# A change to a kernel

A Trainium2 kernel in raw Bass. Each change is traced through the code before it is run; then its result is given, and at the end why.

## The inputs

From the reference program:

~~~python
D_MODEL = 1024
BATCH = 1
SEQ = 512
DEPTH = 1
CHUNK = 64
Q_BLOCK = 128
SB_HEADS = 8
SB_HD = 64
SB_DIM = SB_HEADS * SB_HD
ML_HEADS = 4
ML_HD = 128
ML_DIM = ML_HEADS * ML_HD
CONV_W = 4
MEM_LEN = 256
MEM_HEADS = 4
MEM_HD = 128
MEM_DIM = MEM_HEADS * MEM_HD
N_BRANCH = 3
N_KEYS = 128
N_EXPERTS = N_KEYS * N_KEYS
PEER_HEADS = 8
PEER_QDIM = 256
PEER_HALF = PEER_QDIM // 2
PEER_TOPK = 16
PEER_BLOCK = 128
EPS = 1e-6
IN_COLS = 3 * SB_DIM + 3 * ML_DIM + 2 * ML_HEADS + ML_DIM + MEM_DIM + N_BRANCH * D_MODEL
kernel_name = "hybrid_stickbreak_mlstm_memxattn_peer"
_drawn_inputs = setup_inputs
def setup_inputs(seed: int = 0) -> dict:
    key = jax.random.key(seed)
    ks = jax.random.split(key, 26)
    def nrm(k, shape, scale):
        return jax.random.normal(k, shape, jnp.float32) * scale
    L = DEPTH
    return {
        "x": nrm(ks[0], (BATCH, SEQ, D_MODEL), 1.0),
        "mem": nrm(ks[1], (BATCH, MEM_LEN, D_MODEL), 1.0),
        "g_mix": 1.0 + nrm(ks[2], (L, D_MODEL), 0.1),
        "w_in": nrm(ks[3], (L, D_MODEL, IN_COLS), D_MODEL ** -0.5),
        "b_igate": nrm(ks[4], (L, ML_HEADS), 0.1),
        "b_fgate": 3.0 + nrm(ks[5], (L, ML_HEADS), 0.5),
        "conv_w": nrm(ks[6], (L, CONV_W, 2 * ML_DIM), 0.5),
        "conv_b": nrm(ks[7], (L, 2 * ML_DIM), 0.02),
        "ml_norm_g": 1.0 + nrm(ks[8], (L, ML_HD), 0.1),
        "mem_norm_g": 1.0 + nrm(ks[9], (L, D_MODEL), 0.1),
        "w_mem_kv": nrm(ks[10], (L, D_MODEL, 2 * MEM_DIM), D_MODEL ** -0.5),
        "q_norm_g": 1.0 + nrm(ks[11], (L, MEM_HD), 0.1),
        "k_norm_g": 1.0 + nrm(ks[12], (L, MEM_HD), 0.1),
        "w_sb_o": nrm(ks[13], (L, SB_DIM, D_MODEL), SB_DIM ** -0.5),
        "w_ml_o": nrm(ks[14], (L, ML_DIM, D_MODEL), ML_DIM ** -0.5),
        "w_mem_o": nrm(ks[15], (L, MEM_DIM, D_MODEL), MEM_DIM ** -0.5),
        "b_gate": nrm(ks[16], (L, N_BRANCH * D_MODEL), 0.1),
        "w_out": nrm(ks[17], (L, D_MODEL, D_MODEL), D_MODEL ** -0.5),
        "g_ffn": 1.0 + nrm(ks[18], (L, D_MODEL), 0.1),
        "w_peer_q": nrm(ks[19], (L, D_MODEL, PEER_HEADS * PEER_QDIM), D_MODEL ** -0.5),
        "peer_k1": nrm(ks[20], (L, PEER_HEADS, N_KEYS, PEER_HALF), PEER_HALF ** -0.5),
        "peer_k2": nrm(ks[21], (L, PEER_HEADS, N_KEYS, PEER_HALF), PEER_HALF ** -0.5),
        "peer_u": nrm(ks[22], (L, N_EXPERTS, D_MODEL), D_MODEL ** -0.5),
        "peer_v": nrm(ks[23], (L, N_EXPERTS, D_MODEL), 0.5),
    }
def setup_inputs(seed=0):
    import zlib
    import numpy as np
    out = dict(_drawn_inputs(seed))
    spreads = {}
    factors = {'b_igate': 64.0, 'conv_b': 3.348, 'q_norm_g': 3.16, 'k_norm_g': 3.259}
    for name, (base, spread) in spreads.items():
        noise = np.random.default_rng([zlib.crc32(name.encode()), seed]).standard_normal(out[name].shape)
        drawn = base * np.exp(spread * noise) if base else spread * noise
        out[name] = __import__('jax').numpy.asarray(drawn.astype(out[name].dtype))
    for name, factor in factors.items():
        out[name] = (out[name] * factor).astype(out[name].dtype)
    return out
~~~

## The kernel

This version passes the check below. Parts that the changes do not touch are left out, as marked.

~~~python
from contextlib import ExitStack
import concourse.bass as bass
import numpy as np
from concourse import mybir
F32 = mybir.dt.float32
F32R = mybir.dt.float32r
BF16 = mybir.dt.bfloat16
U32 = mybir.dt.uint32
ALU = mybir.AluOpType
ACT = mybir.ActivationFunctionType
AX = mybir.AxisListType
P = 128
T = 512
TT = T // P
D = 1024
KD = D // P
MEM = 256
MT = MEM // P
SBH, SBD = 8, 64
MLH = 4
NH = 4
HD = 128
BANK = 512
CAUSAL_AT = [0, 512, 1024, 896]
CAUSAL = 1280
EPS = 1e-6
HD_SCALE = HD ** -0.5
# ... lines 28 to 41 left out
PAIRS = SBH // 2
MASKED = -1.0e30
EARLY = (N_GATE + 8, N_GATE + 12, N_GATE + 16)
SPREAD = 128.0
KEEP = 1.0 - 1.0 / SPREAD
I_T, I_IF, I_N, I_KV, I_G, I_BR, I_OUT, I_PQ = 4, 20, 21, 37, 41, 65, 77, 85
# ... lines 48 to 78 left out
C_MIX, C_MEM, C_FFN, C_BGATE, C_CONVW, C_CONVB, C_MLG, C_QG, C_KG, NCOLS = 0, 8, 16, 24, 48, 80, 88, 89, 90, 91
def at_least(eng, sem, value):
    if isinstance(value, int) and value <= 0:
        return
    eng.wait_ge(sem, value)
def build(nc, A, out, gates_dram, pre_dram, acts_dram):
    ctx = ExitStack()
    with ctx:
        def sb(name, cols, dt=F32, rows=P):
            return ctx.enter_context(nc.sbuf_tensor(name, [rows, cols], dt))
        def sem(name):
            return ctx.enter_context(nc.semaphore(name))
# ... lines 91 to 105 left out
        def carve(name, at, size, dt=F32):
            assert at + size <= STORE, (name, at + size)
            with ExitStack() as held:
                if at:
                    held.enter_context(nc.sbuf_tensor("before_" + name, [P, at], F32))
                place[name] = held.enter_context(nc.sbuf_tensor(name, [P, size], dt))
            return place[name][:, :]
        def carve_r(name, at, size):
            return carve(name, at, size, F32R)
        xs = carve("xs", 0, 4096)
        mems = carve("mems", 4096, 2048)
        xT_r = carve_r("xT_r", 6144, 8192)
        w_raw = carve("w_raw", 14336, 4096)
        w_r = carve_r("w_r", 18432, 4096)
# ... lines 120 to 135 stand in the diff
        mask = carve("mask", 50960, P)
        ident_bf = carve("ident_bf", 51088, P, BF16)
# ... lines 138 to 144 stand in the diff
        mem_k = carve("mem_k", 3072, 1024)
# ... lines 146 to 159 stand in the diff
        h_scaled = carve("h_scaled", 22528, 4096)
        junk = carve("junk", 43008, 1024)
        g_row = carve("g_row", 44032, 1024)
        g_line = carve("g_line", 45072, 1024)
        w_x = carve_r("w_x", 46096, 4096)
        u_raw = [carve(f"uraw{s}", at, 1024) for s, at in enumerate((12288, 13312, 22528, 23552))]
        u_pairs = [carve_r(f"u_r{s}", at, 2048) for s, at in enumerate((24576, 36864, 18432, 20480))]
# ... lines 167 to 199 left out
        wy4 = w_y.rearrange("p (s w c) -> p s w c", s=2, w=2)
# ... lines 201 to 204 left out
        x_scaled = projT[:, 0:4096].rearrange("p (n t) -> p n t", t=256)
        mem_scaled = projT[:, 0:2048].rearrange("p (k t) -> p k t", t=MEM)
# ... lines 207 to 213 stand in the diff
        mem_v3 = mem_v.rearrange("p (t c) -> p t c", c=512)
        mem_qT3 = mem_qT.rearrange("p (h t) -> p h t", t=T)
        mem_kT3 = mem_kT.rearrange("p (h t) -> p h t", t=MEM)
        y_ml4 = y_ml.rearrange("p (t h c) -> p t h c", t=TT, c=HD)
        y_ml3 = y_ml.rearrange("p (t c) -> p t c", c=512)
        yT = [y.rearrange("p (g t) -> p g t", t=T) for y in (y_sbT, y_mlT, y_memT)]
        gate_s3 = gate_s.rearrange("p (s c) -> p s c", c=2 * T)
        conv_out = work[:, 0:1024].rearrange("p (s t) -> p s t", t=T)
        lk = [work[:, 0:CAUSAL], work[:, CAUSAL:2 * CAUSAL]]
# ... lines 223 to 228 stand in the diff
            return rows[0:4, n * T:(n + 1) * T]
        r_abs, r_f, r_lf, r_b, r_a, r_max, r_m, r_zero = (row(n) for n in range(8))
        r_all3 = r_all.rearrange("p (h t) -> p h t", t=T)
        S_X, S_Q, S_K, S_ML, S_H = 0, 6, 22, 30, 46
# ... lines 233 to 264 left out
        ps = ctx.enter_context(nc.psum_tensor("ps", [P, 8 * BANK], F32))
# ... lines 266 to 284 left out
        const_set, const_made = sem("const_set"), sem("const_made")
# ... lines 286 to 291 left out
        squared, rooted = sem("squared"), sem("rooted")
        turned, xT_hi, xT_out, memT_hi, memT_out = (
            sem("turned"), sem("xT_hi"), sem("xT_out"), sem("memT_hi"), sem("memT_out"))
        act_step, dve_step = sem("act_step"), sem("dve_step")
# ... lines 296 to 301 left out
        proj_out, n_out, pq_out, h_out, out_tile = sem("proj_out"), sem("n_out"), sem("pq_out"), sem("h_out"), sem("out_tile")
        pre_out, sig_done, br_used, gated = sem("pre_out"), sem("sig_done"), sem("br_used"), sem("gated")
# ... lines 304 to 323 stand in the diff
            sem("mpT_out"), sem("my_done"), sem("my_out"))
        h_rooted, h_normed, hT_done, hT_hi, hT_out = (
# ... lines 326 to 355 left out
        def _(pool):
            pool.memset(ident[:, :], 0.0).then_inc(const_set, 1)
# ... lines 358 to 364 stand in the diff
                               pattern=[[-1, P]], channel_multiplier=1).then_inc(const_made, 1)
            pool.affine_select(out=neg_tri[:, :], in_=neg_tri[:, :], compare_op=ALU.is_ge, fill=0.0, base=0,
                               pattern=[[-1, P]], channel_multiplier=1).then_inc(const_made, 1)
            pool.affine_select(out=mask, in_=mask, compare_op=ALU.is_gt, fill=MASKED, base=0,
                               pattern=[[1, P]], channel_multiplier=-1).then_inc(const_made, 1)
            pool.iota(iota_top[:, :], pattern=[[1, TOPK]], base=0, channel_multiplier=0,
# ... lines 371 to 377 left out
            def low_ws(base, count):
                def four(o, m):
                    for q in range(m):
# ... lines 381 to 383 left out
                        pool.tensor_tensor(wr4[:, n % 2, 1, :], raw3[:, n % 4, :], wr4[:, n % 2, 0, :].bitcast(F32),
                                           ALU.subtract).then_inc(w_lo_ready, 1)
# ... lines 386 to 390 left out
            def low_one(n):
                pool.tensor_tensor(slot_of(n)[:, 1, :], raw3[:, n % 4, :], slot_of(n)[:, 0, :].bitcast(F32),
                                   ALU.subtract).then_inc(w_lo_ready, 1)
# ... lines 394 to 399 left out
            for n in range(2, 6):
                pool.wait_ge(w_hi_ready, n)
                at_least(pool, item_done, n - 3)
                low_one(n)
            low_ws(6, I_IF - 5)
            low_ws(I_IF + 2, I_KV - 1 - I_IF)
# ... lines 406 to 414 stand in the diff
                pool.wait_ge(w_hi_ready, n)
                if n >= I_PQ + 2:
                    pool.wait_ge(item_done, n - 3)
                s_ = slot_of(n)
                pool.tensor_tensor(s_[:, 1, :], raw3[:, n % 4, :], s_[:, 0, :].bitcast(F32),
                                   ALU.subtract).then_inc(w_lo_ready, 1)
# ... lines 421 to 424 left out
            for n in range(N_TOP):
                pool.wait_ge(u_hi, n + 1)
                pool.tensor_tensor(u2[n % 4][:, 1, :], u_raw[n % 4], u2[n % 4][:, 0, :].bitcast(F32),
                                   ALU.subtract).then_inc(u_lo, 1)
        @block.sync
        def _(sp):
# ... lines 431 to 448 left out
            sp.dma_start(wf_raw.rearrange("p (k c) -> p k c", c=MLH),
                         A["w"][weights_of(I_IF) + 1].rearrange("p (k c) -> p k c", c=P)[:, :, 0:MLH]).then_inc(if_in, 16)
# ... lines 451 to 463 left out
            sp.wait_ge(rows_made, 1)
            sp.dma_start(acts_dram[0, 0:4, :], r_max).then_inc(row_out, 16)
            loaded = I_KV - 1
            for m in range(24):
# ... lines 468 to 474 left out
                if m == 20:
                    sp.wait_ge(s_ready, MLH)
# ... lines 477 to 590 left out
        def _(pe):
# ... lines 592 to 726 left out
            def gate_item(m):
                at_least(pe, pre_out, m - (m == GATE_ASIDE))
# ... lines 729 to 731 left out
                n_item(V_AT[j], V_AT[j] % 2, j, 4, mr4, MT)
                gate_item(j)
# ... lines 734 to 740 stand in the diff
                        at = (i * TT + t) * 4
                        ins = turn(bank(6)[:, at:at + 4], r[:, t * P:(t + 1) * P], 4)
                ins.then_inc(cols_turned, 1)
            def causal(s, kt, q0=None):
                q0 = kt if q0 is None else q0
                at = s * 3 * BANK + CAUSAL_AT[kt] + (q0 - kt) * P
                return ps[:, at:at + T - q0 * P]
            def part(buf, kt, q0=None, q1=TT):
                q0 = kt if q0 is None else q0
                return buf[:, CAUSAL_AT[kt] + (q0 - kt) * P:CAUSAL_AT[kt] + (q1 - kt) * P]
# ... lines 751 to 774 left out
            def sb_values(p):
# ... lines 776 to 781 left out
                ins.then_inc(y_done, 1)
# ... lines 783 to 794 left out
            pe.wait_ge(cols_out, 1)
            sb_values(PAIRS - 1)
            gate_item(16)
            def ml_scores(h):
                at_least(pe, num_out, h - 1)
                pe.wait_ge(ml_split_lo, 2 * h + 2)
                for w, (key, query) in enumerate(((4 + h, h), (12 + h, 8 + h))):
                    for kt in range(TT):
                        ins = pe.matmul(causal(h % 2, kt), projR3[:, key, kt * P:(kt + 1) * P],
                                        projR3[:, query, kt * P:T], start=w == 0 and kt != 3, stop=w == 1,
# ... lines 805 to 816 stand in the diff
                ml_scores(h + 1)
                gate_item(17 + h)
# ... lines 819 to 821 left out
            pe.wait_ge(qk_normed, 2)
            pe.wait_ge(num_out, MLH)
# ... lines 824 to 834 left out
            def mem_scores(h):
                at_least(pe, mexp_ready, h - 1)
                for t in range(TT):
                    at = (h % 2) * 2 * BANK + t * MEM
# ... lines 839 to 844 left out
            def turn_ml():
                pe.wait_ge(ml_normed, 2)
                for h in range(MLH):
# ... lines 848 to 850 left out
                    ins.then_inc(mlT_done, 1)
# ... lines 852 to 871 left out
            def branch(b):
                pe.wait_ge(y_hi, b + 1)
                for i in range(4):
                    n, b0 = I_BR + i, 2 * i
                    if isinstance(b, int) and b == 0:
                        pe.wait_ge(*((mlT_out, 2), (mlT_out, MLH), (mpT_out, NH), (my_out, NH))[i])
                    else:
                        pe.wait_ge(br_used, b * 8 + (2 * i - 6))
                    for w in range(2):
# ... lines 881 to 886 left out
                        for e in range(2):
                            for k in range(4):
                                at = (w * 4 + k) * T
# ... lines 890 to 1022 left out
            def gate_group(g, s):
                pe.wait_ge(oh_ready, g + 1)
                at_least(pe, gate_out, g if s % 4 == 0 else g - 2)
                for q in range(GT):
                    for w in range(2):
                        at = (2 + 2 * (s % 4 % 3)) * BANK + q * P
# ... lines 1029 to 1070 left out
        def _(act):
# ... lines 1072 to 1087 left out
            def high_w(n, q, back=2):
# ... lines 1089 to 1092 left out
                act.activation(slot_of(n)[:, 0, :], raw3[:, q, :], ACT.Copy, scale=KEEP).then_inc(w_hi_ready, 1)
            def high_x(k, side):
                act.wait_ge(turned, side * KD + k // 2 * 2 + 2)
                act.activation(side_of(xr4[:, 0], k, side), x_part(k, side), ACT.Copy,
                               scale=cols[:, C_MIX + k:C_MIX + k + 1]).then_inc(xT_hi, 1)
# ... lines 1098 to 1101 left out
            act.activation(wr4[:, 1, 0, :], raw3[:, 1, :], ACT.Copy, scale=KEEP).then_inc(w_one_hi, 1)
# ... lines 1103 to 1108 left out
            act.wait_ge(squared, 1)
            act.activation(roots[:, 0:TT], sums[:, 0:TT], ACT.Sqrt, bias=eps_col[:, :],
                           scale=1.0 / D).then_inc(rooted, 1)
            high_w(3, 3, back=4)
            def mem_high(k):
                act.wait_ge(turned, 2 * KD + k + 2)
                for i in (k, k + 1):
                    act.activation(mr4[:, 0, i, :], mem_part(i), ACT.Copy,
                                   scale=cols[:, C_MEM + i:C_MEM + i + 1]).then_inc(memT_hi, 1)
                for i in (k, k + 1):
                    act.wait_ge(memT_hi, i + 1)
                    act.activation(mem_scaled[:, i, :], mr4[:, 0, i, :].bitcast(F32), ACT.Copy,
                                   scale=SPREAD - 1.0).then_inc(mem_far, 1)
# ... lines 1122 to 1128 left out
            act.activation(roots[:, TT:S_Q], sums[:, TT:S_Q], ACT.Sqrt, bias=eps_col[:, :],
                           scale=1.0 / D).then_inc(rooted, 1)
# ... lines 1131 to 1136 left out
            for n in range(7, I_IF + 3):
                if n == I_IF:
                    act.wait_ge(if_in, 32)
                    act.wait_ge(w_in[I_IF % 4], (I_IF // 4 + 1) * 16)
                    link(act.activation(raw3[:, I_IF % 4, :].rearrange("p (k c) -> p k c", c=P)[:, :, 32:32 + MLH],
                                        wf_raw.rearrange("p (k c) -> p k c", c=MLH), ACT.Copy))
                high_w(n, n % 4)
                if n in SILU_BEHIND:
                    silu(SILU_BEHIND[n])
            act.wait_ge(if_rows, 1)
# ... lines 1147 to 1153 stand in the diff
                    if n > I_N + 2:
                        high_w(n, n % 4)
                    if (b, j) in SILU_AFTER:
# ... lines 1157 to 1165 stand in the diff
                return ps[:, s * 3 * BANK:s * 3 * BANK + CAUSAL]
            def ln_pair(p):
                act.wait_ge(z_ready, p + 1)
                link(act.activation(lk[0], region(0), ACT.Abs))
                for h in range(2):
# ... lines 1171 to 1173 left out
                    act.activation(lk[h], lk[h], ACT.Ln, bias=1.0).then_inc(ln_ready, 1)
            def hi_part(h):
                act.wait_ge(keep_ready, h + 1)
                act.activation(lkr[0][h % 2], lk[h % 2], ACT.Copy).then_inc(keep_hi, 1)
            def exp_part(h):
                act.wait_ge(suffix_done, h + 1)
                at_least(act, y_done, h // 2)
                act.activation(aw[h % 2], region(h % 2), ACT.Exp).then_inc(a_ready, 1)
            def high_ws(*ns):
                for n in ns:
                    high_w(n, n % 4)
# ... lines 1185 to 1190 stand in the diff
                ln_pair(p)
                n = I_G + GATES_IN_KV + 3 * p + 2
                hi_part(2 * p)
                hi_part(2 * p + 1)
                high_ws(n, n + 1)
                exp_part(2 * p)
                exp_part(2 * p + 1)
# ... lines 1198 to 1221 stand in the diff
            act.activation(y_r[:, 0:2048], y_sbT, ACT.Copy, scale=1.0 / SPREAD).then_inc(y_hi, 1)
            high_ws(I_G + 23)
            def mem_exp(h):
                act.wait_ge(mmax_ready, h + 1)
                at_least(act, mpT_done, h - 1)
                for t in range(TT):
                    at = (h % 2) * 2 * BANK + t * MEM
                    d = 8 + (h % 2) * 4 + t
                    ins = act.activation(probs[h % 2][:, t * MEM:(t + 1) * MEM], ps[:, at:at + MEM], ACT.Exp,
                                         bias=den[:, (h % 2) * 4 + t:(h % 2) * 4 + t + 1], accum_out=den[:, d:d + 1])
# ... lines 1232 to 1235 left out
            for h in range(NH):
                act.wait_ge(mpT_done, h + 1)
                at_least(act, my_done, h - 1)
                act.activation(probsT[:, h % 2, :, :], bank(4, 2).rearrange("p (m t) -> p m t", t=T),
                               ACT.Copy).then_inc(mpT_out, 1)
                if h + 2 < NH:
                    mem_exp(h + 2)
                elif h == 2:
                    for q in range(MLH):
                        act.wait_ge(mlT_done, q + 1)
                        act.activation(yT[1][:, q, :], bank(q), ACT.Copy,
                                       scale=cols[:, C_MLG:C_MLG + 1]).then_inc(mlT_out, 1)
            high_ws(I_G + 25)
            act.wait_ge(mlT_out, MLH)
            act.activation(y_r[:, 4096:6144], y_mlT, ACT.Copy, scale=1.0 / SPREAD).then_inc(y_hi, 1)
# ... lines 1251 to 1253 left out
            act.activation(y_r[:, 8192:10240], y_memT, ACT.Copy, scale=1.0 / SPREAD).then_inc(y_hi, 1)
# ... lines 1255 to 1261 left out
            def merged_hi(q):
                act.wait_ge(br_used, 18 + 2 * q)
                act.activation(merged_r[:, q * D:(q + 1) * D], bank(2 * q, 2), ACT.Copy,
                               scale=1.0 / SPREAD).then_inc(m_hi, 1)
# ... lines 1266 to 1292 left out
            def root_h(t):
                c_ = slice(S_H + t, S_H + t + 1)
                link(square_h(1, t))
                act.activation(roots[:, c_], sums[:, c_], ACT.Sqrt, bias=sums[:, S_H + 8 + t:S_H + 9 + t],
                               scale=1.0 / (D * SPREAD * SPREAD)).then_inc(h_rooted, 1)
            def scale_h(t):
                act.wait_ge(h_factors, t + 2)
                for b in range(2):
                    half = slice(b * BANK, (b + 1) * BANK)
                    act.activation(hs3[:, t, half], hs3[:, t, half], ACT.Copy,
                                   scale=rstd[:, S_H + t:S_H + t + 1]).then_inc(h_scaled_act, 1)
# ... lines 1304 to 1375 left out
            def prepare(n, s):
# ... lines 1377 to 1380 left out
                act.activation(w2[:, s, 0, :], wf[:, s % 2, :], ACT.Copy, scale=1.0 / SPREAD).then_inc(w_hi, 1)
# ... lines 1382 to 1395 left out
        def _(dve):
# ... lines 1397 to 1402 left out
            dve.tensor_tensor(rest_r, neg_ones[:, :], neg_tri[:, :], ALU.subtract).then_inc(sb_consts, 1)
            def low_w(n):
                dve.wait_ge(w_hi_ready, max(n, 1))
                at_least(dve, item_done, n - 1)
                dve.tensor_tensor(wr4[:, n % 2, 1, :], raw3[:, n % 4, :], wr4[:, n % 2, 0, :].bitcast(F32),
                                  ALU.subtract).then_inc(w_lo_dve, 1)
# ... lines 1409 to 1412 left out
            dve.scalar_tensor_tensor(out=sb_v[:, 0:D], in0=xs3[:, 0, :], scalar=1.0, in1=xs3[:, 0, :],
                                     op0=ALU.mult, op1=ALU.mult, accum_out=sums[:, 0:1]).then_inc(squared, 1)
            dve.wait_ge(w_in[0], 16)
            dve.tensor_scalar(wr4[:, 0, 0, :], raw3[:, 0, :], KEEP, None, ALU.mult).then_inc(w_hi_ready, 1)
            low_w(0)
            def x_low(k, side):
# ... lines 1419 to 1421 left out
                dve.scalar_tensor_tensor(out=side_of(xr4[:, 1], k, side), in0=x_part(k, side), scalar=key_cols[:, k:k + 1],
                                         in1=x_scaled[:, n, :], op0=ALU.mult, op1=ALU.subtract).then_inc(xT_out, 1)
            def mem_low(k):
                dve.wait_ge(mem_far, k + 1)
                dve.scalar_tensor_tensor(out=mr4[:, 1, k, :], in0=mem_part(k), scalar=key_cols[:, KD + k:KD + k + 1],
                                         in1=mem_scaled[:, k, :], op0=ALU.mult, op1=ALU.subtract).then_inc(memT_out, 1)
# ... lines 1428 to 1430 left out
            dve.tensor_tensor(wr4[:, 1, 1, :], raw3[:, 1, :], wr4[:, 1, 0, :].bitcast(F32), ALU.subtract).then_inc(w_lo_dve, 1)
            for k in range(KD):
                x_low(k, 1)
            dve.wait_ge(rooted, 1)
# ... lines 1435 to 1437 left out
            def take_keys():
                dve.wait_ge(rooted, 2)
# ... lines 1440 to 1443 left out
                                      ALU.mult).then_inc(k_out, 1)
            def square_keys():
# ... lines 1446 to 1452 stand in the diff
                dve.wait_ge(proj_out, g + 1)
                at_least(dve, silu_done, g - 1)
                x_, y_ = projT3[:, 8 + g, :], conv_out[:, g % 2, :]
                w = [cols[:, C_CONVW + g * 4 + k:C_CONVW + g * 4 + k + 1] for k in range(4)]
                link(dve.tensor_scalar(y_, x_, w[3], cols[:, C_CONVB + g:C_CONVB + g + 1], ALU.mult, ALU.add))
# ... lines 1458 to 1480 left out
                    conv(CONV_AFTER[j])
            low_w(I_IF + 1)
# ... lines 1483 to 1489 stand in the diff
            link(dve.tensor_tensor_scan(r_b, r_lf, r_zero, 0.0, ALU.add, ALU.add))
            link(dve.scalar_tensor_tensor(out=r_a, in0=r_max, scalar=bif[:, 0:1], in1=r_b,
                                          op0=ALU.add, op1=ALU.subtract))
            link(dve.tensor_tensor_scan(r_max, r_a, r_a, 0.0, ALU.max, ALU.max))
            dve.tensor_tensor(r_m, r_b, r_max, ALU.add).then_inc(rows_made, 1)
# ... lines 1495 to 1515 left out
            for m in range(3):
                take_gate(m)
                low_w(I_KV + 3 + 2 * m)
                if m == 0:
# ... lines 1520 to 1526 stand in the diff
                                  ALU.mult).then_inc(n_out, 1)
            take_gate(3)
# ... lines 1529 to 1535 stand in the diff
            def norm_k():
                k_ = mem_k.rearrange("p (g c) -> p g c", c=HD)
                dve.tensor_tensor(k_, k_, spread(rstd[:, S_K:S_ML], 8, HD), ALU.mult).then_inc(qk_normed, 1)
            def region(s):
                return ps[:, s * 3 * BANK:s * 3 * BANK + CAUSAL]
            def keep(h):
# ... lines 1542 to 1548 left out
                for k in (2, 1):
                    at = CAUSAL_AT[k] + P
# ... lines 1551 to 1555 left out
            def low_part(h):
                dve.wait_ge(keep_hi, h + 1)
                dve.tensor_tensor(lkr[1][h % 2], lk[h % 2], lkr[0][h % 2].bitcast(F32), ALU.subtract).then_inc(keep_lo, 1)
            def take_y(p):
                dve.wait_ge(y_done, p + 1)
                dve.tensor_scalar(yT[0][:, p, :], bank(6), SPREAD, None, ALU.mult).then_inc(y_out, 1)
            def decay(h):
                if h == 0:
                    dve.wait_ge(row_in, 32)
                    dve.wait_ge(cols_out, 1)
                dve.wait_ge(*((suffix_done, SBH - 1 + h) if h < 2 else (y_done, PAIRS)))
                for kt in range(TT):
                    ins = dve.tensor_scalar(ew[h][:, CAUSAL_AT[kt]:CAUSAL_AT[kt] + T - kt * P],
                                            r_all3[:, h, kt * P:T],
                                            key_cols[:, kt * 4 + h:kt * 4 + h + 1], 0.0, ALU.subtract, ALU.max)
                ins.then_inc(d_ready, 1)
            def split_low(h):
                dve.wait_ge(ml_split_hi, 2 * h + 1)
                dve.scalar_tensor_tensor(out=projR3[:, 8 + h, :], in0=projR3[:, h, :].bitcast(F32), scalar=1.0 - SPREAD,
                                         in1=projT3[:, 8 + h, :], op0=ALU.mult, op1=ALU.add).then_inc(ml_split_lo, 1)
                dve.wait_ge(ml_split_hi, 2 * h + 2)
                dve.tensor_tensor(projR3[:, 12 + h, :], projT3[:, 12 + h, :], projR3[:, 4 + h, :].bitcast(F32),
                                  ALU.subtract).then_inc(ml_split_lo, 1)
# ... lines 1579 to 1582 left out
            for p in range(PAIRS):
# ... lines 1584 to 1593 left out
                if p == PAIRS - 1:
                    dve.wait_ge(cols_turned, 1)
                    dve.tensor_copy(key_cols[:, :], bank(6)[:, 0:32]).then_inc(cols_out, 1)
                    decay(0)
                if 1 <= p < PAIRS - 1:
                    split_low(p - 1)
                take_gate(m + 2)
                if p == 0:
                    norm_q()
                elif p == 1:
                    norm_k()
# ... lines 1605 to 1636 stand in the diff
                    split_low(3)
                    take_gate(18)
            dve.wait_ge(num_out, MLH)
# ... lines 1640 to 1646 stand in the diff
            def scale_ml(half):
                y_ = y_ml[:, half * D:(half + 1) * D].rearrange("p (g c) -> p g c", c=HD)
                dve.tensor_tensor(y_, y_, spread(rstd[:, S_ML + half * 8:S_ML + half * 8 + 8], 8, HD),
                                  ALU.mult).then_inc(ml_normed, 1)
            gate_ml()
            take_gate(21)
            dve.wait_ge(ml_factors, 2)
# ... lines 1654 to 1666 left out
            def low_y(b):
                dve.wait_ge(y_hi, b + 1)
                dve.scalar_tensor_tensor(out=y_r[:, b * 4096 + 2048:(b + 1) * 4096],
                                         in0=y_r[:, b * 4096:b * 4096 + 2048].bitcast(F32), scalar=1.0 - SPREAD,
                                         in1=(y_sbT, y_mlT, y_memT)[b], op0=ALU.mult, op1=ALU.add).then_inc(y_lo, 1)
# ... lines 1672 to 1677 left out
            for h in range(NH):
# ... lines 1679 to 1685 left out
                dve.tensor_scalar(yT[2][:, h, :], bank(6), SPREAD, None, ALU.mult).then_inc(my_out, 1)
                if h + 2 < NH:
                    mem_share(h + 2)
            def gate_branch(b, i):
# ... lines 1690 to 1698 left out
                for e in range(2):
# ... lines 1700 to 1702 left out
                    dve.tensor_tensor(m_ if b == 1 else bank(g), bank(g), m_, ALU.add).then_inc(br_used, 1)
            def merged_lo(q):
                dve.wait_ge(m_hi, q + 1)
                dve.scalar_tensor_tensor(out=merged_r[:, 4096 + q * D:4096 + (q + 1) * D],
                                         in0=merged_r[:, q * D:(q + 1) * D].bitcast(F32), scalar=1.0 - SPREAD,
                                         in1=bank(2 * q, 2), op0=ALU.mult, op1=ALU.add).then_inc(m_lo, 1)
# ... lines 1709 to 1774 left out
            def top16(vals, idx, width, src, src2):
                n = len(vals)
                def at(x, g):
# ... lines 1778 to 1982 left out
~~~

## The check

Each version is built for the chip and then run in the instruction-level simulator with its race detector on. The run must end, and the outputs must be finite and agree with the reference within bounds. A version can fail by a data race, a semaphore race, a deadlock, NaN or inf, wrong values, a read of memory that it has not written, or a refusal by the build. The simulator fills memory that was never written with NaN and refuses most reads of bytes that still belong to an earlier tile. The race detector takes semaphore waits and drains, with what follows from them, as order. Queue order serves between TensorE's matmuls and transposes, except in the row-tile case below; on another engine it does not order a compute instruction's write after an earlier compute instruction's read, whatever the distance. It also counts as data races, when nothing orders them, two engines on one PSUM bank and 32-partition quadrant, reads included; two matmuls from different row tiles of one tiling mode into one bank and quadrant; and two Pool instructions in which different Q7 cores both read or both write the same 16 partitions, the cores being counted from each operand's start partition. A wait on an engine's compute instruction covers its earlier compute instructions. Most reads of SBUF or PSUM bytes last written under another tensor's name are refused, padding included.

## Change 1, to the kernel above

~~~diff
--- before.py
+++ after.py
@@ -120,16 +120,16 @@
         projT = carve("projT", 22528, 8192)
         projT_r = carve_r("projT_r", 22528, 8192)
         sb_v = carve("sb_v", 30720, 2048)
-        ml_v = carve("ml_v", 32768, TT * MLH * (HD + 1))
-        ml_o = carve("ml_o", 34832, 2048)
-        mem_q = carve("mem_q", 36880, 2048)
-        y_sbT = carve("y_sbT", 38928, 2048)
+        ml_v = carve("ml_v", 32768, TT * MLH * (HD + 2))
+        ml_o = carve("ml_o", 34848, 2048)
+        mem_q = carve("mem_q", 36896, 2048)
+        y_sbT = carve("y_sbT", 38944, 2048)
         y_mlT = carve("y_mlT", 22528, 2048)
-        y_memT = carve("y_memT", 43024, 2048)
-        rows = carve("rows", 40976, 4096)
-        wf_raw = carve("wf_raw", 50192, KD * MLH)
-        r_all = carve("r_all", 40976, 2048)
-        work = carve("work", 45072, 5120)
+        y_memT = carve("y_memT", 43040, 2048)
+        rows = carve("rows", 40992, 4096)
+        wf_raw = carve("wf_raw", 50208, KD * MLH)
+        r_all = carve("r_all", 40992, 2048)
+        work = carve("work", 45088, 5120)
         memT_r = carve_r("memT_r", 46096, 4096)
         tri_r = carve_r("tri_r", 50704, P)
         ones_r = carve_r("ones_r", 50832, P)
@@ -138,7 +138,7 @@
         mask_bf = carve("mask_bf", 51152, P, BF16)
         rest_r = carve_r("rest_r", 51216, P)
         rstd_b = carve("rstd_b", 51344, T)
-        w_y = carve_r("w_y", 36880, 4096)
+        w_y = carve_r("w_y", 36896, 4096)
         rstd_p = carve("rstd_p", 31744, T)
         mem_qT = carve("mem_qT", 0, 2048)
         mem_kT = carve("mem_kT", 2048, 1024)
@@ -146,14 +146,17 @@
         mem_v = carve("mem_v", 4096, 1024)
         qk_squares = carve("qk_squares", 0, 3072)
         lk_hi = carve_r("lk_hi", 0, 2 * CAUSAL)
-        lk_lo = carve_r("lk_lo", 45072, 2 * CAUSAL)
+        lk_lo = carve_r("lk_lo", 45088, 2 * CAUSAL)
         pre_stage = carve("pre_stage", 5120, 1024)
-        y_ml = carve("y_ml", 40976, 2048)
+        aw_r = carve_r("aw_r", 45088 + 2 * CAUSAL, 2 * CAUSAL)
+        ml_v_low = carve_r("ml_v_low", 32768, TT * MLH * (HD + 2))
+        ml_v_high = [carve_r(f"ml_v_high{t}", at, MLH * (HD + 2)) for t, at in enumerate((43040, 43560, 44080, 30720))]
+        y_ml = carve("y_ml", 40992, 2048)
         squares = carve("squares", 24576, 2048)
         mergedT = carve("mergedT", 22528, 4096)
         x_again = carve("x_again", 26624, 4096)
         y_r = carve_r("y_r", 30720, 12288)
-        gate_s = carve("gate_s", 45072, 4096)
+        gate_s = carve("gate_s", 45088, 4096)
         merged_r = carve_r("merged_r", 30720, 8192)
         h_res = carve("h_res", 0, 4096)
         hT_r = carve_r("hT_r", 4096, 8192)
@@ -207,7 +210,8 @@
         qryT3 = qryT.rearrange("p (g t) -> p g t", t=T)
         keysT3 = keysT.rearrange("p (g k) -> p g k", k=NKEYS)
         sb_v3 = sb_v.rearrange("p (t c) -> p t c", c=512)
-        ml_v4 = ml_v.rearrange("p (t h c) -> p t h c", t=TT, c=HD + 1)
+        ml_v4 = ml_v.rearrange("p (t h c) -> p t h c", t=TT, c=HD + 2)
+        ml_v_parts = (ml_v_high, [ml_v_low[:, t * MLH * (HD + 2):(t + 1) * MLH * (HD + 2)] for t in range(TT)])
         ml_o3 = ml_o.rearrange("p (t c) -> p t c", c=512)
         mem_q3 = mem_q.rearrange("p (t c) -> p t c", c=512)
         mem_k3 = mem_k.rearrange("p (t c) -> p t c", c=512)
@@ -223,6 +227,8 @@
         lkr = [(x[:, 0:CAUSAL], x[:, CAUSAL:2 * CAUSAL]) for x in (lk_hi, lk_lo)]
         aw = [work[:, 2 * CAUSAL:3 * CAUSAL], work[:, 3 * CAUSAL:4 * CAUSAL]]
         ew = lk + aw
+        ew_hi = [lkr[0][h % 2] for h in range(MLH)]
+        ew_lo = [lkr[1][0], lkr[1][1], aw_r[:, 0:CAUSAL], aw_r[:, CAUSAL:2 * CAUSAL]]
         probs = [work[:, 0:1024], work[:, 1024:2048]]
         probsT = work[:, 2048:4096].rearrange("p (s m t) -> p s m t", s=2, t=T)
         def row(n):
@@ -304,20 +310,20 @@
         pre_stored = [sem(f"pre_stored{s}") for s in range(2)]
         pre_back = [sem(f"pre_back{s}") for s in range(4)]
         y_hi, y_lo, m_hi, m_lo = sem("y_hi"), sem("y_lo"), sem("m_hi"), sem("m_lo")
-        if_ln = sem("if_ln")
-        rows_made, thr_made, cols_turned, cols_out = sem("rows_made"), sem("thr_made"), sem("cols_turned"), sem("cols_out")
+        rows_made, if_made, cols_turned, cols_out = sem("rows_made"), sem("if_made"), sem("cols_turned"), sem("cols_out")
         conv_done, silu_done, x_far = sem("conv_done"), sem("silu_done"), sem("x_far")
-        qk_squared, qk_rooted, qk_normed = sem("qk_squared"), sem("qk_rooted"), sem("qk_normed")
+        qk_normed = sem("qk_normed")
         z_ready, ln_ready, keep_ready = sem("z_ready"), sem("ln_ready"), sem("keep_ready")
         sb_consts, keep_hi, keep_lo = sem("sb_consts"), sem("keep_hi"), sem("keep_lo")
         abs_ready = sem("abs_ready")
         suffix_done, a_ready, y_done, y_out = sem("suffix_done"), sem("a_ready"), sem("y_done"), sem("y_out")
         ml_split_hi, ml_split_lo = sem("ml_split_hi"), sem("ml_split_lo")
+        v_split_hi, v_split_lo, weighed, weighed_hi = sem("v_split_hi"), sem("v_split_lo"), sem("weighed"), sem("weighed_hi")
         s_ready, d_ready, e_ready, e_masked, w_ready, num_done, num_out = (
             sem("s_ready"), sem("d_ready"), sem("e_ready"), sem("e_masked"), sem("w_ready"), sem("num_done"),
             sem("num_out"))
-        ml_squared, ml_factors, ml_normed, mlT_done, mlT_out = (
-            sem("ml_squared"), sem("ml_factors"), sem("ml_normed"), sem("mlT_done"), sem("mlT_out"))
+        ml_factors, ml_normed, mlT_done, mlT_out = (
+            sem("ml_factors"), sem("ml_normed"), sem("mlT_done"), sem("mlT_out"))
         qkT_done, qkT_out = sem("qkT_done"), sem("qkT_out")
         ms_ready, mmax_ready, mexp_ready, mp_ready, mpT_done, mpT_out, my_done, my_out = (
             sem("ms_ready"), sem("mmax_ready"), sem("mexp_ready"), sem("mp_ready"), sem("mpT_done"),
@@ -358,7 +364,7 @@
             pool.memset(neg_tri[:, :], -1.0).then_inc(const_set, 1)
             pool.memset(neg_ones[:, :], -1.0).then_inc(const_set, 1)
             pool.memset(eps_col[:, :], EPS).then_inc(const_set, 1)
-            pool.memset(ml_v4[:, :, :, HD:HD + 1], 1.0).then_inc(const_set, 1)
+            pool.memset(ml_v4[:, :, :, HD:HD + 2], 1.0).then_inc(const_set, 1)
             pool.memset(mask, 0.0).then_inc(const_set, 1)
             pool.wait_ge(const_set, CONSTS)
             pool.affine_select(out=ident[:, :], in_=ident[:, :], compare_op=ALU.not_equal, fill=1.0, base=0,
@@ -406,9 +412,18 @@
             for n in V_AT[1:]:
                 low_ws(n, 1)
             low_ws(I_G + GATES_IN_KV, 14)
+            def low_v(t):
+                pool.wait_ge(v_split_hi, t + 1)
+                n = MLH * (HD + 2)
+                at_least(pool, v_split_lo, t)
+                pool.tensor_tensor(ml_v_low[:, t * n:t * n + n], ml_v[:, t * n:t * n + n],
+                                   ml_v_high[t].bitcast(F32), ALU.subtract).then_inc(v_split_lo, 1)
             for h in range(MLH):
                 pool.wait_ge(e_ready, h + 1)
                 keep_causal(ew[h], e_masked)
+                if h < 2:
+                    low_v(2 * h)
+                    low_v(2 * h + 1)
             low_ws(I_G + 18, I_PQ - 1 - I_G - 18)
             pool.wait_ge(h_normed, TT)
             for n in range(I_PQ, I_PQ + 4):
@@ -734,7 +749,7 @@
             pe.wait_ge(n_out, 4 * TT + MT)
             pe.wait_ge(sb_consts, 5)
             def turn_rows():
-                pe.wait_ge(thr_made, 1)
+                pe.wait_ge(if_made, 2)
                 pe.wait_ge(y_out, PAIRS - 1)
                 for i, r in enumerate((r_a, r_m)):
                     for t in range(TT):
@@ -805,12 +820,15 @@
                                         skip_group_check=True)
                 ins.then_inc(s_ready, 1)
             def ml_values(h):
+                pe.wait_ge(v_split_lo, TT)
                 pe.wait_ge(w_ready, h + 1)
                 for t in range(TT):
-                    at = (h % 2 * 3 + t // 2) * BANK + (t % 2) * (HD + 1)
+                    at = (h % 2 * 3 + t // 2) * BANK + (t % 2) * (HD + 2)
                     for kt in range(t + 1):
-                        ins = pe.matmul(ps[:, at:at + HD + 1], part(ew[h], kt, t, t + 1), ml_v4[:, kt, h, :],
-                                        start=kt == 0, stop=kt == t)
+                        for w, weights in enumerate((ew_hi[h], ew_lo[h])):
+                            ins = pe.matmul(ps[:, at:at + HD + 2], part(weights, kt, t, t + 1),
+                                            ml_v_parts[w][kt][:, h * (HD + 2):(h + 1) * (HD + 2)],
+                                            start=kt + w == 0, stop=kt == t and w == 1)
                 ins.then_inc(num_done, 1)
             for h in (0, 2):
                 ml_scores(h)
@@ -1147,7 +1165,7 @@
             link(act.activation(r_abs, r_zero, ACT.Abs, bias=bif[:, 1:2]))
             link(act.activation(r_abs, r_abs, ACT.Exp, scale=-1.0))
             high_w(I_N + 2, (I_N + 2) % 4)
-            act.activation(r_abs, r_abs, ACT.Ln, bias=1.0).then_inc(if_ln, 1)
+            act.activation(r_abs, r_abs, ACT.Ln, bias=1.0).then_inc(if_made, 1)
             for b in range(4):
                 for j in range(4):
                     n = I_N + 4 * b + j + 2
@@ -1157,9 +1175,9 @@
                         silu(SILU_AFTER[b, j])
             for n in range(I_KV + 2, I_G + GATES_IN_KV):
                 high_w(n, n % 4)
-            act.wait_ge(qk_squared, 2)
+            act.wait_ge(squared, 3)
             act.activation(roots[:, S_Q:S_ML], sums[:, S_Q:S_ML], ACT.Sqrt, bias=eps_col[:, :],
-                           scale=1.0 / HD).then_inc(qk_rooted, 1)
+                           scale=1.0 / HD).then_inc(rooted, 1)
             high_w(I_G + 4, (I_G + 4) % 4)
             high_w(I_G + 5, (I_G + 5) % 4)
             def region(s):
@@ -1185,6 +1203,13 @@
             def split_high(h):
                 act.activation(projR3[:, h, :], projT3[:, 8 + h, :], ACT.Copy, scale=1.0 / SPREAD).then_inc(ml_split_hi, 1)
                 act.activation(projR3[:, 4 + h, :], projT3[:, 12 + h, :], ACT.Copy, scale=KEEP).then_inc(ml_split_hi, 1)
+            def high_v(t):
+                n = MLH * (HD + 2)
+                act.activation(ml_v_high[t], ml_v[:, t * n:t * n + n], ACT.Copy, scale=KEEP).then_inc(v_split_hi, 1)
+            def high_e(h):
+                act.wait_ge(weighed, h + 1)
+                at_least(act, num_done, h - 1)
+                act.activation(ew_hi[h], ew[h], ACT.Copy, scale=1.0 / SPREAD).then_inc(weighed_hi, 1)
             act.wait_ge(silu_done, 8)
             act.preload_act_table_set("natural_log_exp_and_others")
             for p in range(PAIRS):
@@ -1198,24 +1223,35 @@
                 high_ws(n + 2)
                 if p == 0:
                     act.wait_ge(rows_made, 1)
-                    act.activation(r_m, r_m, ACT.Exp, scale=-1.0).then_inc(thr_made, 1)
+                    act.activation(r_m, r_m, ACT.Exp, scale=-1.0).then_inc(if_made, 1)
                 if p < PAIRS - 1:
                     split_high(p)
             for h in range(MLH):
                 act.wait_ge(d_ready, h + 1)
                 act.activation(ew[h], ew[h], ACT.Exp, scale=-1.0).then_inc(e_ready, 1)
                 if h == 0:
+                    act.wait_ge(cols_turned, 1)
+                    for t in range(TT - 1):
+                        high_v(t)
+                if h == 1:
                     split_high(MLH - 1)
+                    act.wait_ge(y_done, PAIRS)
+                    high_v(TT - 1)
+            for h in range(2):
+                high_e(h)
             high_ws(I_G + 18, I_G + 19)
             act.activation(ml_o, ml_o, ACT.Sigmoid).then_inc(ml_factors, 1)
-            high_ws(I_G + 20, I_G + 21, I_G + 22)
+            high_ws(I_G + 20)
+            for h in range(2, MLH):
+                high_e(h)
+            high_ws(I_G + 21, I_G + 22)
             act.wait_ge(qk_normed, 2)
             for h in range(NH):
                 act.wait_ge(qkT_done, h + 1)
                 act.activation(mem_qT3[:, h, :], bank(h), ACT.Copy, scale=qg_scaled[:, 0:1]).then_inc(qkT_out, 1)
             act.wait_ge(qkT_done, NH + 1)
             act.activation(mem_kT, bank(4, 2), ACT.Copy, scale=cols[:, C_KG:C_KG + 1]).then_inc(qkT_out, 1)
-            act.wait_ge(ml_squared, 1)
+            act.wait_ge(squared, 4)
             act.activation(roots[:, S_ML:S_H], sums[:, S_ML:S_H], ACT.Sqrt, bias=eps_col[:, :],
                            scale=1.0 / HD).then_inc(ml_factors, 1)
             act.wait_ge(y_out, PAIRS)
@@ -1446,7 +1482,7 @@
                 dve.wait_ge(k_out, MT)
                 link(dve.tensor_tensor(qk_squares[:, 2048:3072], mem_k, mem_k, ALU.mult))
                 dve.tensor_reduce(sums[:, S_K:S_ML], qk_squares[:, 2048:3072].rearrange("p (g c) -> p g c", c=HD), AX.X,
-                                  ALU.add).then_inc(qk_squared, 1)
+                                  ALU.add).then_inc(squared, 1)
             dve.wait_ge(row_in, 16)
             link(dve.tensor_copy(rstd_b.rearrange("q (t p) -> q t p", p=P), rstd_p.rearrange("q (p t) -> q t p", p=P)))
             def conv(g):
@@ -1483,7 +1519,7 @@
             dve.wait_ge(item_done, I_N)
             dve.tensor_tensor(r_zero, bank(0)[32:32 + MLH, :], rstd_b[32:32 + MLH, :], ALU.mult).then_inc(if_rows, 1)
             dve.tensor_tensor(r_max, bank(0)[0:MLH, :], rstd_b[0:MLH, :], ALU.mult).then_inc(if_rows, 1)
-            dve.wait_ge(if_ln, 1)
+            dve.wait_ge(if_made, 1)
             link(dve.tensor_scalar(r_f, r_zero, bif[:, 1:2], 0.0, ALU.add, ALU.min))
             dve.memset(r_zero, 0.0)
             link(dve.tensor_tensor(r_lf, r_f, r_abs, ALU.subtract))
@@ -1520,7 +1556,7 @@
                     dve.wait_ge(n_out, 4 * TT)
                     link(dve.tensor_tensor(qk_squares[:, 0:2048], mem_q, mem_q, ALU.mult))
                     dve.tensor_reduce(sums[:, S_Q:S_K], qk_squares[:, 0:2048].rearrange("p (g c) -> p g c", c=HD), AX.X,
-                                      ALU.add).then_inc(qk_squared, 1)
+                                      ALU.add).then_inc(squared, 1)
             dve.wait_ge(item_done, V_AT[3] + 1)
             for t in range(MT):
                 dve.tensor_scalar(mem_v3[:, t, :], bank(4 + t), rstd[:, TT + t:TT + t + 1], None,
@@ -1529,7 +1565,7 @@
             def spread(col, n, m):
                 return col.unsqueeze(2).broadcast_to([P, n, m])
             def norm_q():
-                dve.wait_ge(qk_rooted, 1)
+                dve.wait_ge(rooted, 3)
                 link(dve.reciprocal(rstd[:, S_Q:S_ML], roots[:, S_Q:S_ML]))
                 q_ = mem_q.rearrange("p (g c) -> p g c", c=HD)
                 dve.tensor_tensor(q_, q_, spread(rstd[:, S_Q:S_K], 16, HD), ALU.mult).then_inc(qk_normed, 1)
@@ -1605,32 +1641,37 @@
             decay(1)
             take_y(PAIRS - 1)
             decay(2)
+            decay(3)
             take_gate(16)
-            decay(3)
+            split_low(2)
             def weigh(h):
                 dve.wait_ge(e_masked, h + 1)
                 dve.wait_ge(s_ready, h + 1)
-                dve.scalar_tensor_tensor(out=ew[h], in0=region(h % 2), scalar=HD_SCALE * SPREAD, in1=ew[h],
-                                         op0=ALU.mult, op1=ALU.mult).then_inc(w_ready, 1)
+                dve.scalar_tensor_tensor(out=ew[h], in0=region(h % 2), scalar=HD_SCALE * SPREAD * SPREAD, in1=ew[h],
+                                         op0=ALU.mult, op1=ALU.mult).then_inc(weighed, 1)
+            def low_e(h):
+                dve.wait_ge(weighed_hi, h + 1)
+                dve.scalar_tensor_tensor(out=ew_lo[h], in0=ew_hi[h].bitcast(F32), scalar=1.0 - SPREAD, in1=ew[h],
+                                         op0=ALU.mult, op1=ALU.add).then_inc(w_ready, 1)
             def divide(h):
                 dve.wait_ge(num_done, h + 1)
                 base = h % 2 * 3 * BANK
-                d_ = ps[:, base:base + 2 * BANK].rearrange("p (a b) -> p a b", b=BANK)[:, :, HD:2 * HD + 2:HD + 1]
+                d_ = ps[:, base:base + 2 * BANK].rearrange("p (a b) -> p a b", b=BANK)[:, :, HD:2 * HD + 3:HD + 2]
                 m_ = key_cols[:, 16 + h:32:4].rearrange("p (a b) -> p a b", b=2)
                 o_ = den[:, 0:4].rearrange("p (a b) -> p a b", b=2)
                 link(dve.scalar_tensor_tensor(out=o_, in0=d_, scalar=-1.0, in1=m_, op0=ALU.mult, op1=ALU.max))
                 link(dve.tensor_tensor(o_, o_, d_, ALU.max))
                 link(dve.reciprocal(den[:, 4:8], den[:, 0:4]))
                 for t in range(TT):
-                    at = (h % 2 * 3 + t // 2) * BANK + (t % 2) * (HD + 1)
+                    at = (h % 2 * 3 + t // 2) * BANK + (t % 2) * (HD + 2)
                     ins = dve.tensor_scalar(y_ml4[:, t, h, :], ps[:, at:at + HD], den[:, 4 + t:5 + t], None, ALU.mult)
                 ins.then_inc(num_out, 1)
             for h in (0, 2):
                 weigh(h)
                 weigh(h + 1)
+                low_e(h)
+                low_e(h + 1)
                 take_gate(17 + h)
-                if h == 0:
-                    split_low(2)
                 divide(h)
                 divide(h + 1)
                 if h == 0:
@@ -1640,7 +1681,7 @@
             link(dve.tensor_tensor(squares, y_ml, y_ml, ALU.mult))
             take_gate(20)
             dve.tensor_reduce(sums[:, S_ML:S_H], squares.rearrange("p (g c) -> p g c", c=HD), AX.X,
-                              ALU.add).then_inc(ml_squared, 1)
+                              ALU.add).then_inc(squared, 1)
             def gate_ml():
                 dve.wait_ge(ml_factors, 1)
                 link(dve.scalar_tensor_tensor(out=y_ml, in0=y_ml, scalar=SPREAD, in1=ml_o, op0=ALU.mult, op1=ALU.mult))
~~~

### Trace

1. The hunks in order.
- Carves: `ml_v` grows from 2064 to 2080 words. `ml_o`, `mem_q`, `y_sbT`, `y_memT`, `rows`, `wf_raw`, `r_all`, `work`, `w_y`, `lk_lo`, `y_ml` and `gate_s` move up by 16. New: `aw_r`, `ml_v_low`, four `ml_v_high`.
- Views: `ml_v4` gets c=130; `ml_v_parts`, `ew_hi`, `ew_lo` are new.
- Semaphores: `if_ln`/`thr_made` become `if_made`; `qk_squared`/`ml_squared` go into `squared`, `qk_rooted` into `rooted`. Four are new. The count is 5 out, 5 in.
- Pool: the memset covers two columns, and `low_v` is added in the `e_ready` loop.
- PE: `turn_rows` waits `if_made` 2; `ml_values` runs two matmuls per kt, 130 wide.
- ACT: `high_v` and `high_e` are added, weights I_G+20..22 regrouped, waits renamed.
- DVE: renamed increments; `decay(3)` and `split_low(2)` earlier; `weigh` scales by SPREAD twice; `low_e` is new; `divide` strides by 130.

2. Layout. `ml_v` 32768+2080=34848, `ml_o` to 36896, `mem_q` to 38944, `y_sbT` to 40992, `rows` to 45088, `work` 45088+5120=50208, `wf_raw` to 50240, below `tri_r` at 50704. `r_all` and `y_ml` end at 43040, where `y_memT` starts. `aw_r` at 45088+2560 lies exactly on `aw`, and `lk_lo` on `lk`. `y_memT` now ends at 45088 and crosses the fixed `g_line` at 45072 by 16 words. `g_line` already lay on `gate_s`, which the branches use after `y_memT` is consumed; its load is left out, so nothing more can be said. Carves in lines 167 to 199 are unseen as well.

3. Arithmetic of the split. With ew_hi = e/128+a, ew_lo = e-127·ew_hi = e/128-127a, v_hi = 127v/128+b, v_lo = v/128-b, the sum ew_hi·v_hi + ew_lo·v_lo is ev/128 + 128ab. The cross terms cancel. The factor 1/128 is repaid by `HD_SCALE * SPREAD * SPREAD`. The pairing in `zip` form is (`ew_hi`, `ml_v_high`) at w=0 and (`ew_lo`, `ml_v_low`) at w=1, which agrees. The ones columns become 127/128 and 1/128, so the denominator carries the same scale as the numerator.

4. PSUM of `ml_values`. For h=0, t=0: columns 0..129 of bank 0; t=1: 130..259; t=2, 3: bank 1. For h=3: banks 3 and 4. `start=kt + w == 0` is true once per t. Could t=1's start harm t=0? It clears bits, not data, as the Trainium skill's PSUM page states, and t=0's group is closed. `divide` reads columns 128 and 258: slice 128:259:130 gives both. The numerator at 130 for t=1 matches `at`. Width 130 is even and within a bank.

5. Scores against values in one bank. `weigh(h)` reads `region(h % 2)`, then `ml_values(h)` overwrites it. PE waits `w_ready` h+1, raised by `low_e(h)`, which comes after `weigh(h)` on DVE; a wait covers earlier ones. `high_e` touches SBUF only. `ml_scores(2)` waits `num_out` 1.

6. `ml_v_high[0..2]` at 43040, 43560 and 44080 lies on r_a (43040), r_max (43552), r_m (44064) and r_zero (44576). Are all their readers done when ACT writes? PE reads r_a and r_m in `turn_rows`: ACT has `act.wait_ge(cols_turned, 1)`. r_max is read by the DMA to `acts_dram`, and `high_v(0)` has no `row_out` wait. But it follows `act.wait_ge(d_ready, 1)`, and `decay(0)` waits `row_in` 32, the load that brings the row back. That load's own `row_out` wait is in unseen lines, yet without it the DRAM round trip would already be unordered. r_zero is last read before `rows_made`, which ACT has waited. Ordered.

7. `ml_v_high[3]` at 30720..31240 lies on `sb_v`. The PE reader is `sb_values`, finished at `y_done` 4, and ACT has `act.wait_ge(y_done, PAIRS)` before `high_v(TT - 1)`. Later `y_r[:, 0:2048]` overwrites it, after `squared` 4, which follows `num_out` 4 and hence all the values matmuls.

8. Names and initial writes of `ml_v`. ACT reads all 520 words of each t: data written earlier and covered by `d_ready`, the two last columns by Pool's memset, ordered through the weights Pool split for PE. The data writer is left out; it goes through `ml_v4` by name. Pool rewrites those bytes as `ml_v_low` after `v_split_hi` t+1, so ACT's read is over; PE reads only the `ml_v_low` name after `v_split_lo` 4. Both operands of the Pool instruction are in SBUF and start at partition 0.

9. `ew`. `weigh(0)` writes work, raises `weighed` 1; `high_e(0)` waits it, writes lk_hi; `low_e(0)` waits `weighed_hi` 1, reads work and writes lk_lo on the same words element for element, as `low_part` does. h=2 writes `ew_hi[0]` again: `at_least(act, num_done, 1)` means `ml_values(0)` ended, and with it `low_e(0)`'s read. h=3 waits 2. The first write over the suffix operands in `lk_hi` comes after ACT's wait on `suffix_done` 8. `mem_qT` at 0 is written after `qkT_done`, behind PE's `num_out` 4.

10. Deadlock. ACT: e_ready 1, cols_turned (already needed by `decay(0)`), high_v 0-2, e_ready 2, split_high(3), y_done 4, high_v 3, e_ready 3 and 4, high_e(0), high_e(1). DVE reaches `weigh(0)` after decay(3), take_gate(16) and split_low(2), whose `ml_split_hi` 6 comes from the pair loop. PE does gate 16, ml_scores(0), (1), gate 17, with weights up to I_G+17 made before. None needs `high_e`. Then low_e(0), (1), values, divide. I_G+18 and 19 follow; I_G+20 needs the slot of gate 18, which PE can reach since take_gate(17) and values 0, 1 have what they need. high_e(2) needs weigh(2), after `take_gate(18)` and `s_ready` 3; `ml_split_lo` 6 and 8 are met. Gate 19 has its weights. I_G+21 and 22 follow. Pool's `low_v(3)` needs only ACT's y_done wait. No cycle appears; the exact place of gate 18 on PE is left out.

11. Merged counters. `if_made`: Ln is 1, Exp is 2, both ACT, the second behind `rows_made`. `rooted`: waits 1, 2, 3 match three ACT increments. `squared`: one visible DVE increment, then keys and queries make 3, ml makes 4. A hidden extra increment would upset it; the printed lines show none. All are on one engine.

12. Weighing. No fault is found. The riskiest new access is the write of `ml_v_high` over the gate rows, closed by `act.wait_ge(cols_turned, 1)` together with `d_ready`. What remains is unseen: carves next to the shifted buffers and the count of `squared`. The forecast is a pass.

Verdict before the run: it passes the check (chance of passing: 82 in 100).

### Result

The version failed with a data race.

~~~text
RaceCondition: Single-core race (core 0)
READ(memT_r) without proper synchronization with prior op WRITE(work) which is Activation instruction #40, but this READ is only synchronized with Activation instructions through #38.
Prior Instruction I-7229 : ACT Activation wait:S[mem_in1]>=16 out=[dt.float32@work_set:[[5120, 128], [1, 1024]], dt.float32@sums_set+5:[[64, 128], [1, 1]]] in=[dt.float32@mems_set+1024:[[2048, 128], [1, 1024]], 0, 1, 0] func=ActivationFunctionType.Square  update:S[act_step]++1
Current Instruction I-1939 :  PE Matmult wait:S[memT_hi]>=2 out=[dt.float32@ps_set+3072:[[4096, 128], [1, 512]]] in=[dt.float32r@w_r_set+2048:[[4096, 128], [1, 512]], dt.float32r@memT_r_set:[[4096, 128], [1, 128]]] start_tensor_calc=True stop_tensor_calc=False tile_size=(128, 128) tile_position=(0, 0) 
~~~

## Trying a fix

The PE matmul I-1939 reads memT_r columns 0 to 127 as its moving operand. The ACT Square I-7229 writes 1024 columns of work from column 0. The change moved work from 45072 to 45088, so that write now covers 45088 to 46111, while memT_r stayed at 46096: 16 words are shared. Before, 45072+1024 ended exactly at 46096. PE's wait orders it only after Activation instruction #38, and the Square is #40. The repair has to restore disjoint ranges. memT_r at 46112 ends at 50208, exactly where the change put wf_raw, so the old layout is kept shifted by 16. This also parts memT_r from conv_out, the same 1024 columns. An added wait would leave the Square able to overwrite converted memory data. w_x and g_line are likely used only after the gates.

~~~diff
--- before.py
+++ after.py
@@ -131,5 +131,5 @@
         r_all = carve("r_all", 40992, 2048)
         work = carve("work", 45088, 5120)
-        memT_r = carve_r("memT_r", 46096, 4096)
+        memT_r = carve_r("memT_r", 46112, 4096)
         tri_r = carve_r("tri_r", 50704, P)
         ones_r = carve_r("ones_r", 50832, P)
~~~

The Square's 1024 columns now end at 46112, where memT_r begins, and memT_r ends at 50208, where wf_raw begins, so the reported pair shares no byte. No semaphore or space total changes. The risk is a second fault behind this one: g_line at 45072 crosses the end of y_memT, w_x at 46096 crosses the first 1024 columns of gate_s, and their loads rest on left-out waits. These uses likely come late enough, so a pass is more likely than not. Chance of passing: 82 in 100.

The patched version passed the check.

The pass confirms that the 16 shared words were the fault; the patched version was not run on a chip. The patch cures it, adds no wait and gives nothing up. The first text calls `memT_r` the moving operand. The message gives it `[1, 128]` and the output `[1, 512]`, so `memT_r` is stationary and `w_r` moving. That `w_x` and `g_line` are used after the gates is a guess at left-out lines.

## Why change 1 failed

The deciding rule is the check's: semaphore waits, and what follows from them, give order between engines. The Trainium skill's architecture page likewise calls unsynchronized access to the same memory a real hazard. Before the change no order was needed here, because the 1024 columns of `work` that the Square writes and the split memory shared no byte. A chip could multiply squares of `mems` in place of the memory's high part (not run).

The trace in hindsight. Step 2 went wrong. It compared the moved buffers with each other, with `tri_r` and with `g_line`, and set `aw_r` and `lk_lo` against `work`. It never placed `memT_r`, an unchanged line directly under the moved `work`.

The printed `conv_out = work[:, 0:1024]` gives a user of exactly the slice whose end had to be recomputed. The later `n_item(V_AT[j], V_AT[j] % 2, j, 4, mr4, MT)` indicates that the split memory is still read after the convolutions have begun, so this writer alone exposed the overlap before the run.

Step 12 was therefore wrong to leave only unseen carves and the count of `squared` as risk. The 16-word crossing of `y_memT` and `g_line` noted in step 2 remains in the patched version, which passes, and is not what the message names.

To carry over. When a change shifts a scratch buffer in a hand-placed layout, recompute the end of each slice used from it against every carve that stayed at a fixed address, especially one that previously began exactly at that end. A new overlap is a fault only where the accesses to the shared bytes are not ordered, or where one overwrites data that is still to be read.
